# A change to a kernel

A Trainium2 kernel in Tile for eight cores. Each change is traced through the code before it is run; then its result is given, and at the end why.

## The inputs

From the reference program:

~~~python
D_MODEL = 1024
BATCH = 1
SEQ = 512
DEPTH = 2
CTX_LEN = 256
GRID_W = 64
N_EVEN = (DEPTH + 1) // 2
N_ODD = DEPTH // 2
EPS = 1e-6
M_HEADS = 4
M_HEAD_DIM = D_MODEL // M_HEADS
M_WIDTH = M_HEADS * M_HEAD_DIM
M_CHUNK = 128
M_CONV = 3
P_WINDOWS = (2, 4, 8, 16)
P_GROUPS = len(P_WINDOWS)
P_GROUP_DIM = D_MODEL // P_GROUPS
P_WIDTH = P_GROUPS * P_GROUP_DIM
AB_WIDTH = M_WIDTH + P_WIDTH
N_GATE = 4 * M_HEADS
GATE_OFF = 5 * M_WIDTH + 2 * P_WIDTH
AB_IN = GATE_OFF + N_GATE
A_HEADS = 16
A_KV_HEADS = 4
A_GROUP = A_HEADS // A_KV_HEADS
A_HEAD_DIM = D_MODEL // A_HEADS
A_WIDTH = A_HEADS * A_HEAD_DIM
A_KV_WIDTH = A_KV_HEADS * A_HEAD_DIM
A_WINDOW = 128
A_BLOCK = 128
A_BAND = A_BLOCK + 2 * A_WINDOW
ROPE_BASE = 10000.0
C_IN = 2 * A_WIDTH + 2 * A_KV_WIDTH
kernel_name = 'hybrid_mlstm_pool_swa_diffusion_trunk'
f32 = jnp.float32
_drawn_inputs = setup_float32
def setup_float32(seed: int = 0) -> dict:
    key = jax.random.key(0)
    ks = jax.random.split(key, 20)
    nrm = lambda k, shape, s: jax.random.normal(k, shape, f32) * s
    kg = jax.random.split(ks[9], 2)
    i_bias = nrm(kg[0], (N_EVEN, 2, M_HEADS), 0.1)
    f_bias = jnp.linspace(3.0, 6.0, M_HEADS, dtype=f32) + nrm(kg[1], (N_EVEN, 2, M_HEADS), 0.1)
    return {
        'x': nrm(ks[0], (BATCH, SEQ, D_MODEL), 1.0),
        'c': nrm(ks[1], (BATCH, D_MODEL), 1.0),
        'ctx': nrm(ks[2], (BATCH, CTX_LEN, D_MODEL), 1.0),
        'c_ctx': nrm(ks[3], (D_MODEL,), 1.0),
        'w_mod': nrm(ks[4], (DEPTH, D_MODEL, 3 * D_MODEL), 0.5 * D_MODEL ** -0.5),
        'b_mod': nrm(ks[5], (DEPTH, 3 * D_MODEL), 0.01),
        'g_pre': 1.0 + nrm(ks[6], (DEPTH, D_MODEL), 0.02),
        'g_post': 1.0 + nrm(ks[7], (DEPTH, D_MODEL), 0.02),
        'ab_w_in': nrm(ks[8], (N_EVEN, D_MODEL, AB_IN), D_MODEL ** -0.5),
        'ab_b_gate': jnp.stack([i_bias, f_bias], axis=2).reshape(N_EVEN, N_GATE),
        'ab_conv': nrm(ks[10], (N_EVEN, M_CONV, 2 * M_WIDTH), M_CONV ** -0.5),
        'ab_mnorm': 1.0 + nrm(ks[11], (N_EVEN, M_WIDTH), 0.02),
        'ab_pool_w': nrm(ks[12], (N_EVEN, P_GROUPS, P_GROUP_DIM, P_GROUP_DIM), P_GROUP_DIM ** -0.5),
        'ab_pool_scale': 1.0 + nrm(ks[13], (N_EVEN, P_WIDTH), 0.02),
        'ab_w_out': nrm(ks[14], (N_EVEN, AB_WIDTH, D_MODEL), AB_WIDTH ** -0.5),
        'c_w_in': nrm(ks[15], (N_ODD, D_MODEL, C_IN), D_MODEL ** -0.5),
        'c_sink': nrm(ks[16], (N_ODD, A_HEADS), 1.0),
        'c_w_out': nrm(ks[17], (N_ODD, A_WIDTH, D_MODEL), A_WIDTH ** -0.5),
    }
def setup_float32(seed=0):
    import zlib
    import numpy as np
    out = dict(_drawn_inputs(seed))
    spreads = {}
    factors = {'g_pre': 3.705, 'g_post': 7.055, 'ab_mnorm': 22.064, 'ab_pool_scale': 8.0, 'c_sink': 64.0}
    for name, (base, spread) in spreads.items():
        noise = np.random.default_rng([zlib.crc32(name.encode()), seed]).standard_normal(out[name].shape)
        drawn = base * np.exp(spread * noise) if base else spread * noise
        out[name] = __import__('jax').numpy.asarray(drawn.astype(out[name].dtype))
    for name, factor in factors.items():
        out[name] = (out[name] * factor).astype(out[name].dtype)
    return out
def setup_inputs():
    return {k: jnp.asarray(v).astype(jnp.bfloat16) for k, v in setup_float32(0).items()}
~~~

## The kernel

This version passes the check below. Parts that the changes do not touch are left out, as marked.

~~~python
from contextlib import ExitStack
import numpy as np
import ml_dtypes
import concourse.bass as bass
from concourse import mybir
from concourse.replica_groups import (
    PhysicalAddress,
    get_dma_mask_from_physical,
    logical_to_physical_core_id,
)
BF = mybir.dt.bfloat16
HF = mybir.dt.float16
F32 = mybir.dt.float32
AF = mybir.ActivationFunctionType
OP = mybir.AluOpType
ET = mybir.EngineType
AX = mybir.AxisListType
# ... lines 18 to 31 left out
def _tables():
    ta = np.zeros((8, 128, 160), np.float32)
    tg = np.zeros((8, 128, 1024), np.float32)
    tm = np.zeros((8, 128, 768), np.float32)
    tf = np.zeros((8, 128, 192), np.float32)
    for r in range(8):
# ... lines 38 to 46 left out
        for tap in range(3):
            src = (2 - 2 * hf, 1, 2 * hf)[tap]
            for a in range(2):
                for j in range(2):
                    ta[r, src * 16 + a * 8 + h * 2 + j, 144 + tap * 4 + a * 2 + j] = 1
# ... lines 52 to 71 left out
        for blk in range(2):
            for q in range(32):
                tq = (_qa(r), _qb(r))[blk] + q
                row = np.zeros(384)
                for R in range(8):
                    for i in range(32):
                        own = (_qa(R), _qb(R))[blk] + i
                        if abs(own - tq) > 128:
                            row[R * 32 + i] = -BIG
                        if R < 4:
                            oth = (_qa(R), _qb(R))[1 - blk] + i
                            if abs(oth - tq) > 128:
                                row[256 + R * 32 + i] = -BIG
                for i4 in range(4):
                    tm[r, i4 * 32 + q, blk * 384:(blk + 1) * 384] = row
        inv = 10000.0 ** (-np.arange(16) / 16.0)
        for blk in range(2):
            for q in range(32):
                tq = (_qa(r), _qb(r))[blk] + q
                ang = np.concatenate([(tq // 64) * inv, (tq % 64) * inv])
                c, s = np.cos(ang), np.sin(ang)
                for d in range(64):
                    sg = -s[d // 2] if d % 2 == 0 else s[d // 2]
                    for two in range(2):
                        tf[r, two * 64 + d, blk * 32 + q] = c[d // 2]
                        tf[r, two * 64 + d, 64 + blk * 32 + q] = sg
# ... lines 98 to 106 left out
    return ta.astype(f16), tg.astype(f16), tm.astype(bf16), tf
def _static():
    ident = np.eye(128)
# ... lines 110 to 112 left out
    sb = np.concatenate([ident, swap], 1).astype(np.float16)
    i = np.arange(128)
    le = (i[:, None] <= i[None, :]).astype(np.float32)
    ge = le.T.copy()
# ... lines 117 to 122 left out
    sf = np.concatenate(
        [ident, ident[::-1], le, ge, (1 - le) * BIG, (1 - ge) * BIG, sel, pair], 1
    ).astype(bf16)
    return sb, sf
def _peer(arm, r):
    pa = arm.pa
    log = arm.logical - arm.logical % 8 + r
    phys = logical_to_physical_core_id(log % 128, pa.node_id)
    q = PhysicalAddress.from_phys(phys, node_id=pa.node_id)
    mask = get_dma_mask_from_physical(pa.phys, q.phys)
    return dict(pid=q.pnc, routing_id=q.rid, dma_engine_mask=mask)
def _engines(arm, r):
    log = arm.logical - arm.logical % 8 + r
    phys = logical_to_physical_core_id(log % 128, arm.pa.node_id)
    q = PhysicalAddress.from_phys(phys, node_id=arm.pa.node_id)
    return bin(get_dma_mask_from_physical(q.phys, arm.pa.phys)).count("1")
def kernel(tc, ins, outs):
    nc = tc.nc
    V, A, T, S, Pl = nc.vector, nc.scalar, nc.tensor, nc.sync, nc.gpsimd
    SYNC = mybir.DependencyInfo(mybir.DependencyClass.Sync, mybir.DependencyReason.DATA)
    def after(inst, other):
        tc.add_manual_dep(inst.ins, other.ins.name, SYNC, reason="throttle")
# ... lines 145 to 152 left out
    NLE, EXPS = "natural_log_exp_and_others", "exp_and_others"
    with (
        tc.sbuf_pool(name="sb", bufs=1) as sb,
        tc.sbuf_pool(name="wk", bufs=2) as wk,
        tc.tile_pool(name="dr", bufs=1, space=bass.MemoryType.DRAM) as dr,
        tc.manual_schedule(engines={ET.SP, ET.Activation, ET.PE}),
        ExitStack() as phase,
    ):
        ps = phase.enter_context(tc.psum_pool(name="ps", bufs=4))
        ps2 = phase.enter_context(tc.psum_pool(name="ps2", bufs=2))
        def pst():
            return ps.tile([128, 512], F32, name="ps1", tag="ps1")
        def psh():
            return ps.tile([128, 1024], HF, name="ps1b", tag="ps1")
        def pst2():
            return ps2.tile([128, 2, 512], F32, name="psd", tag="psd")
        wz = sb.tile([128, 512], BF, name="wz")
        V.memset(wz[:], 0.0)
        def warm(n):
            pw = pst()
            for _ in range(n):
                T.matmul(pw[:], lhsT=wz[:, 0:128], rhs=wz[:], start=True, stop=True)
        WM = ins["w_mod"].rearrange("l (k p) c -> l p k c", p=128)
        wmods = [sb.tile([128, 8, 384], BF, name="wmod0", tag="wmod")]
        vrc = sb.tile([16, 128], BF, name="vrc")
        vrm = sb.tile([80, 128], BF, name="vrm")
        vrv = sb.tile([48, 128], BF, name="vrv")
        sbt = sb.tile([128, 1280], HF, name="sbt")
        S.dma_start(out=vrc[0:8, :], in_=ins["c"][0].rearrange("(k p) -> k p", p=128))
        A.dma_start(out=vrc[8:16, :], in_=ins["c_ctx"].rearrange("(k p) -> k p", p=128))
        S.dma_start(out=sbt[:, 0:256], in_=SBt[:, 0:256])
        S.dma_start(out=wmods[0][:], in_=WM[0])
        A.preload_act_table_set(NLE)
        A.dma_start(out=vrm[0:48, :], in_=ins["b_mod"].rearrange("l (k p) -> (l k) p", p=128))
        A.dma_start(out=vrm[48:64, :], in_=ins["g_pre"].rearrange("l (k p) -> (l k) p", p=128))
# ... lines 188 to 192 left out
        x16 = sb.tile([128, 8, 1024], BF, name="x16", tag="x16")
        xt = x16[:, 0:4, :]
        xn = x16[:, 4:8, :].bitcast(HF)
        X, C = ins["x"][0], ins["ctx"][0]
        S.dma_start(out=xt[:, 1, :], in_=X[bass.ds(128 + 128 * hf, 128), :])
        S.dma_start(out=xt[:, 2, :], in_=X[bass.ds(384 * hf, 128), :])
# ... lines 199 to 201 left out
        S.dma_start(out=xt[8:16, 3, :], in_=X[bass.ds(256 - 8 * hf, 8), :])
        S.dma_start(out=xt[:, 0, :], in_=C[bass.ds(128 * hf, 128), :])
        A.dma_start(out=vrv[:], in_=ins["ab_conv"][0].rearrange("t (c p) -> (t c) p", p=128))
        brow = sb.tile([1, 16], BF, name="brow")
        A.dma_start(out=brow[:], in_=ins["ab_b_gate"][:, :])
        tf = sb.tile([128, 192], F32, name="tf")
        Wi = ins["ab_w_in"][0].rearrange("(k p) c -> p k c", p=128)
        wv = sb.tile([128, 8, 272], BF, name="wv", tag="wv")
        wkk = sb.tile([128, 8, 256], BF, name="wkk", tag="wkk")
        wq = sb.tile([128, 8, 256], BF, name="wq", tag="wq")
        w16 = sb.tile([128, 8, 1024], BF, name="w16", tag="w16")
# ... lines 213 to 218 left out
        sf = sb.tile([128, 1024], F32, name="sf")
        sfb = sb.tile([128, 1024], BF, name="sfb", tag="PX")
        S.dma_start(out=sfb[:], in_=SFt[:])
        Pl.tensor_copy(sf[:], sfb[:])
        identf, Jf, LE, GE = (sf[:, i * 128:(i + 1) * 128] for i in range(4))
        maskX, maskY = sf[:, 512:640], sf[:, 640:768]
        Gm = sb.tile([128, 1024], HF, name="Gm")
        poolw = sb.tile([128, 2, 256], BF, name="poolw")
        rowv = sb.tile([1, 512], BF, name="rowv")
        woA = sb.tile([128, 8, 1024], BF, name="woA", tag="woA")
        woB = sb.tile([128, 8, 1024], BF, name="woB", tag="woB")
        WO = ins["ab_w_out"][0].rearrange("(k p) c -> p k c", p=128)
        CW = ins["c_w_in"][0].rearrange("(k p) c -> p k c", p=128)
        CO = ins["c_w_out"][0].rearrange("(gp two i d) c -> two d gp i c", gp=2, two=2, i=4)
        cwkv = sb.tile([128, 8, 512], BF, name="cwkv")
        tm = sb.tile([128, 768], BF, name="tm")
        sinkr = sb.tile([4, 4], BF, name="sinkr")
        ident = sbt[:, 0:128]
        swap = sbt[:, 128:256]
# ... lines 238 to 241 left out
        ones_b = sb.tile([128, 128], BF, name="ones_b")
# ... lines 243 to 245 left out
        def rsqrt(out, ss, n, p):
            A.activation(out, ss, AF.Ln, scale=1.0 / n, bias=epsc[0:p, :])
            A.activation(out, out, AF.Exp, scale=-0.5)
        warm(7)
        pcs_ = pst()
        T.matmul(pcs_[:, 0:16], lhsT=vrc[:], rhs=ident[0:16, 0:16], start=True, stop=True)
        e16 = sb.tile([128, 16], F32, name="e16")
        A.activation(e16[:], pcs_[:, 0:16], AF.Exp, scale=-1.0)
        V.tensor_scalar(e16[:], e16[:], 1.0, None, OP.add)
        V.reciprocal(e16[:], e16[:])
        cs = sb.tile([128, 8, 2], HF, name="cs")
        V.tensor_tensor(cs[:].rearrange("p k j -> p j k"), pcs_[:, 0:16].rearrange("p (j k) -> p j k", j=2),
                        e16[:].rearrange("p (j k) -> p j k", j=2), OP.mult)
        trig = []
        def mod_send(l):
            pm = pst()
# ... lines 262 to 274 left out
        def mod_finish(l, ev):
            md = sb.tile([128, 24, 2], F32, name=f"md{l}")
            V.tensor_tensor(
                md[:], ev[:].rearrange("p r (c j) -> p (r c) j", j=2),
                bmod[:, l, :].rearrange("p (c o) -> p c o", o=1).broadcast_to([128, 24, 2]), OP.add,
            )
            gs = sb.tile([128, 2, 8], F32, name=f"gs{l}")
            for j in range(2):
                V.scalar_tensor_tensor(gs[:, j, :], md[:, 8:16, j], 1.0, gpre[:, l * 8:(l + 1) * 8], OP.add, OP.mult)
# ... lines 284 to 286 left out
        pvt = pst()
        T.matmul(pvt[:, 0:64], lhsT=vrm[0:64, :], rhs=ident[0:64, 0:64], start=True, stop=True)
        vc = sb.tile([128, 64], F32, name="vc")
        A.copy(vc[:], pvt[:, 0:64])
        bmod = vc[:, 0:48].rearrange("p (l c) -> p l c", l=2)
        gpre = vc[:, 48:64]
        warm(6)
# ... lines 294 to 298 left out
        junk = sb.tile([128, 1024], BF, name="junk")
        junk2 = sb.tile([128, 1024], BF, name="junk2", tag="PY")
# ... lines 301 to 303 left out
        for t, p, eng in TT:
            if eng == 0:
                A.activation(junk[0:p, :], xt[0:p, t, :], AF.Square, accum_out=ss[0:p, t:t + 1])
            else:
                V.scalar_tensor_tensor(junk2[0:p, :], xt[0:p, t, :], 1.0, xt[0:p, t, :], OP.mult, OP.mult,
                                       accum_out=ss[0:p, t:t + 1])
            rsqrt(rs0[0:p, t:t + 1], ss[0:p, t:t + 1], 1024, p)
            V.tensor_scalar(xn[0:p, t, :], xt[0:p, t, :], rs0[0:p, t:t + 1], None, OP.mult)
            for k in range(8):
                dst = pT[k // 4][:, k % 4, :]
                if t < 3:
                    T.transpose(dst[:, OFF[t]:OFF[t] + 128], xn[:, t, k * 128:(k + 1) * 128], perm)
                else:
                    T.transpose(dst[:, 0:288].rearrange("p (a b) -> p a b", b=144)[:, :, 0:8],
                                xn[0:16, 3, k * 128:(k + 1) * 128], permh)
        pvt = pst()
        T.matmul(pvt[:, 64:76], lhsT=vrv[:], rhs=tb[0:48, 144:156], start=True, stop=True)
        cvw = sb.tile([128, 12], F32, name="cvw")
        A.copy(cvw[:], pvt[:, 64:76])
        md0, gs0 = mod_finish(0, ev0)
        KO = (0, 1, 6, 2, 3, 7, 4, 5)
        for k in KO:
            src = pT[k // 4][:, k % 4, :]
            for j, (lo, hi) in enumerate(((144, 408), (0, 136))):
                if k < 6:
                    V.tensor_scalar(hxT[:, k, lo:hi], src[:, lo:hi], gs0[:, j, k:k + 1], md0[:, k, j:j + 1], OP.mult, OP.add)
                else:
                    A.activation(hxT[:, k, lo:hi], src[:, lo:hi], AF.Identity, scale=gs0[:, j, k:k + 1], bias=md0[:, k, j:j + 1])
# ... lines 332 to 340 left out
        def conv(pp, dst, ci, j):
            wp, wm, wn = (cvw[:, tap * 4 + ci * 2 + j:tap * 4 + ci * 2 + j + 1] for tap in range(3))
            y1 = wk.tile([128, 400], F32, name="cy1", tag="cy1")
            A.activation(y1[:], pp[:, 1:401], AF.Identity, scale=wm)
            V.scalar_tensor_tensor(y1[:], pp[:, 0:400], wp, y1[:], OP.mult, OP.add)
            V.scalar_tensor_tensor(dst[:, j, 0:128], pp[:, 2:130], wn, y1[:, 0:128], OP.mult, OP.add)
            return V.scalar_tensor_tensor(dst[:, j, 128:384], pp[:, 146:402], wn, y1[:, 144:400], OP.mult, OP.add)
        warm(3)
        pvs = {t: pst() for t in (1, 2, 0)}
        for t in (1, 2, 0):
            for k in KO:
                T.matmul(pvs[t][:, 0:272], lhsT=hxT[:, k, OFF[t]:OFF[t] + 128], rhs=wv[:, k, :], start=k == 0, stop=k == 5)
            T.matmul(pvs[t][:, 256:272], lhsT=ones_b[0:1, :], rhs=brow[:], start=False, stop=True, skip_group_check=True)
            V.tensor_copy(g16[:, t, :], pvs[t][:, 256:272])
            A.copy(vown[:, t, 0:256], pvs[t][:, 0:256])
        gsel = sb.tile([128, 3, 4, 16], F32, name="gsel")
        g4 = sb.tile([128, 3, 4], F32, name="g4")
        V.tensor_tensor(
            gsel[:],
            g16[:].rearrange("p t (o c) -> p t o c", o=1).broadcast_to([128, 3, 4, 16]),
            tf[:, 128:192].rearrange("p (o f c) -> p o f c", o=1, f=4).broadcast_to([128, 3, 4, 16]),
            OP.mult,
        )
        V.tensor_reduce(g4[:], gsel[:], axis=AX.X, op=OP.add)
# ... lines 365 to 367 left out
        V.scalar_tensor_tensor(fab[:], g4v[:, :, :, 1], -1.0, g4v[:, :, :, 1], OP.mult, OP.min)
        A.activation(fab[:], fab[:], AF.Exp)
        A.activation(fab[:], fab[:], AF.Ln, bias=1.0)
# ... lines 371 to 385 left out
        wmods.append(sb.tile([128, 8, 384], BF, name="wmod1", tag="wmod"))
# ... lines 387 to 389 left out
        xres = sb.tile([96, 1024], BF, name="xres", tag="wv")
        qa = ((pid + 4) % 8) * 32
        S.dma_start(out=xres[0:32, :], in_=X[bass.ds(qa, 32), :])
        S.dma_start(out=xres[32:48, :], in_=C[bass.ds(pid * 16, 16), :])
        S.dma_start(out=xres[48:80, :], in_=X[bass.ds(256 + pid * 32, 32), :])
        S.dma_start(out=xres[80:96, :], in_=C[bass.ds(128 + pid * 16, 16), :])
        gp_ = sb.tile([128, 3, 2, 2], F32, name="gp")
# ... lines 397 to 406 left out
        for j in range(2):
            pk_ = pst()
# ... lines 409 to 416 left out
        Pl.memset(sbt[:, 256:1280], 0.0)
        for m in range(2):
            for o in range(2):
                for e in range(2):
                    c0 = 256 + m * 512 + (o * 2 + e) * 128 + o * 64
                    Pl.tensor_copy(sbt[e * 64:e * 64 + 64, c0:c0 + 64],
                                   sbt[e * 64:e * 64 + 64, m * 128 + e * 64:m * 128 + e * 64 + 64])
        S.dma_start(out=sinkr[:], in_=ins["c_sink"][0].rearrange("(g i) -> g i", i=4))
        S.dma_start(out=tm[:], in_=core_rows(TM))
        cwz = sb.tile([128, 8, 1024], BF, name="cwz", tag="x16")
        S.dma_start(out=cwkv[:], in_=CW[:, :, 1024:1536])
        for i in range(4):
            S.dma_start(out=cwz[:, 2 * i:2 * i + 2, :], in_=CW[:, 2 * i:2 * i + 2, 1536:2560])
        A.preload_act_table_set(EXPS)
        def q_half(j):
            pq_ = pst()
# ... lines 433 to 437 left out
        def ug_tile(t):
            pp = pst()
            for k in range(8):
                T.matmul(pp[:, 0:256], lhsT=hxT[:, k, OFF[t]:OFF[t] + 128], rhs=wug[:, k, :], start=k == 0, stop=k == 7)
            A.copy(ugo[:, t, :], pp[:, 0:256])
# ... lines 443 to 461 left out
        for d in range(2):
            V.tensor_tensor_scan(off[:, d, :], ones_f[:, 0:6], arr[:, 1, d, :], 0.0, OP.mult, OP.add)
        V.tensor_tensor(off[:], off[:], arr[:, 1], OP.subtract)
        pc = pst()
        offv = off[:].rearrange("p d c -> p (d c)")
        for g, mat in enumerate((LE, GE)):
            T.matmul(pc[:, g * 12:(g + 1) * 12], lhsT=mat, rhs=lf, start=True, stop=False)
            T.matmul(pc[:, g * 12:(g + 1) * 12], lhsT=ones_f[:], rhs=offv, start=False, stop=True)
        ug_tile(2)
        pp = pst()
# ... lines 472 to 476 left out
        A.copy(ugh[:], pp[0:16, 0:256])
# ... lines 478 to 489 left out
        V.tensor_tensor(ac[:], am[:, 0], am[:, 1], OP.add)
        pr = pst()
        T.matmul(pr[0:12, 0:128], lhsT=am[:, 0].rearrange("p d c -> p (d c)"), rhs=identf, start=True, stop=False)
        T.matmul(pr[0:12, 0:128], lhsT=am[:, 1].rearrange("p d c -> p (d c)"), rhs=Jf, start=False, stop=True)
        prow = pst()
        T.matmul(prow[:], lhsT=ones_b[0:1, :], rhs=rowv[:], start=True, stop=True)
        wrow = sb.tile([128, 512], F32, name="wrow")
        A.activation(wrow[:, 0:256], prow[:, 0:256], AF.Copy, scale=0.25)
        A.activation(wrow[:, 256:512], prow[:, 256:512], AF.Copy, scale=0.5)
        pooled = sb.tile([128, 2, 384], HF, name="pooled")
        for j in range(2):
            pp = pst()
            js = slice(j * 128, (j + 1) * 128)
# ... lines 503 to 507 left out
            A.copy(pooled[:, j, :], pp[:, 0:384])
# ... lines 509 to 512 left out
        pr2 = pst()
        T.matmul(pr2[0:1, 0:12], lhsT=R1[:, 127:128], rhs=identf[0:12, 0:12], start=True, stop=True)
# ... lines 515 to 518 left out
        def send_tile(t, msg, c0, eng):
            pt = psh()
            for f in range(2):
                T.transpose(pt[:, f * 128:(f + 1) * 128], yb[:, t, c0 + f * 128:c0 + (f + 1) * 128], perm)
            msgv = msg[:].rearrange("p s (f c) -> p s f c", c=48)
            if t == 0:
                o_ap = msgv[:, :, :, 32:48].rearrange("p s f c -> p f s c")
                i_ap = pt[:, 0:256].rearrange("p (f s c) -> p f s c", f=2, s=8)
            else:
                o_ap = msgv[:, (t - 1) * 4:t * 4, :, 0:32].rearrange("p s f c -> p f s c")
                i_ap = pt[:, 0:256].rearrange("p (f s c) -> p f s c", f=2, s=4)
            (V.tensor_copy if eng == 0 else A.copy)(o_ap, i_ap)
        def pg_tile(t):
            pp = pst()
            for k in range(8):
                T.matmul(pp[:, 0:256], lhsT=hxT[:, k, OFF[t]:OFF[t] + 128], rhs=wpg[:, k, :], start=k == 0, stop=k == 7)
            th = wk.tile([128, 256], F32, name="th", tag="th")
            A.activation(th[:], pp[:, 0:256], AF.Tanh, scale=0.5)
            V.scalar_tensor_tensor(th[:], th[:], 1.0, pp[:, 0:256], OP.add, OP.mult)
            Pl.tensor_tensor(spg[:, t, :], th[:], wrow[:, 256:512], OP.mult)
        def mix_tile(t):
            pm = pst()
            for j in range(2):
                T.matmul(pm[:, 0:256], lhsT=pooled[:, j, t * 128:(t + 1) * 128], rhs=poolw[:, j, :], start=j == 0, stop=j == 1)
            V.tensor_tensor(yb[:, t, 256:512], pm[:, 0:256], spg[:, t, :], OP.mult)
# ... lines 544 to 550 left out
        pr3 = pst()
# ... lines 552 to 559 left out
        mcol = pst()
        for d in range(2):
            for t in range(3):
                row = d * 6 + OWNPOS[d][t]
                T.matmul(Mb[:, d, t * 128:(t + 1) * 128],
                         lhsT=identf[0:12, row:row + 1].broadcast_to([12, 128]),
                         rhs=M[:, d, :], start=True, stop=True)
            T.matmul(mcol[:, d * 12:(d + 1) * 12], lhsT=M[:, d, :], rhs=identf[0:12, 0:12], start=True, stop=True)
# ... lines 568 to 571 left out
        for d in range(2):
            for t in range(3):
                pos = OWNPOS[d][t]
                V.tensor_tensor(fl[:, t, d:d + 1], Bc[:, d, pos:pos + 1],
                                mcol[:, d * 12 + d * 6 + pos:d * 12 + d * 6 + pos + 1], OP.add)
        A.activation(fl[:], fl[:], AF.Exp, scale=-1.0)
# ... lines 578 to 583 left out
        for i, t in enumerate((1, 2, 0)):
            V.scalar_tensor_tensor(dX[:, i, :], Mb[:, 0, t * 128:(t + 1) * 128], acol(0, OWNPOS[0][t]), maskX,
                                   OP.subtract, OP.add)
        for i, t in enumerate((2, 1, 0)):
            V.scalar_tensor_tensor(dY[:, i, :], Mb[:, 1, t * 128:(t + 1) * 128], acol(1, OWNPOS[1][t]), maskY,
                                   OP.subtract, OP.add)
        A.activation(WX[:, 0:1152].rearrange("p (b c) -> p b c", c=384)[:, :, 0:128], dX[:], AF.Exp, scale=-1.0)
        A.activation(WY[:, 128:1280].rearrange("p (b c) -> p b c", c=384)[:, :, 0:128], dY[:], AF.Exp, scale=-1.0)
        def wexp(W, o, d, pos, lo, hi):
            A.activation(W[:, o:o + hi - lo], Mb[:, d, lo:hi], AF.Exp, scale=-1.0, bias=acol(d, pos))
# ... lines 594 to 603 left out
        def a2a(dst, src):
            with tc.collective(replica_groups=G8, shared_outs=[dst[:]], sems=1) as cc:
                (rs,) = cc.sems
                inc = cc.remote_dma_broadcast_einops(dst[:], src[:], remote_sem=rs, rearrange="R P S F -> S P R F")
                trig.append(cc.last_trigger)
                cc.wait_inc(rs, inc, acquire=[dst[:]])
# ... lines 610 to 612 left out
        ogt = sb.tile([128, 3, 256], F32, name="ogt", tag="ogt")
        szw = sb.tile([128, 3, 256], F32, name="szw", tag="szw")
        def oz_tile(t):
            pp = pst()
            for k in range(8):
                T.matmul(pp[:], lhsT=hxT[:, k, OFF[t]:OFF[t] + 128], rhs=woz[:, k, :], start=k == 0, stop=k == 7)
            A.activation(ogt[:, t, :], pp[:, 0:256], AF.Tanh, scale=0.5)
            th = wk.tile([128, 256], F32, name="th", tag="th")
            A.activation(th[:], pp[:, 256:512], AF.Tanh, scale=0.5)
            V.scalar_tensor_tensor(th[:], th[:], 1.0, pp[:, 256:512], OP.add, OP.mult)
            Pl.tensor_tensor(szw[:, t, :], th[:], wrow[:, 0:256], OP.mult)
        PX = sb.tile([128, 1792], HF, name="PX", tag="PX")
        PY = sb.tile([128, 1280], HF, name="PY", tag="PY")
        ISC = 1.0 / 16.0
        def score(src, t, lo):
            sp = pst()
            for j in range(2):
                T.matmul(sp[:, lo:384], lhsT=src[:, j, t * 128:(t + 1) * 128], rhs=qT[:, j, lo:384], start=j == 0, stop=j == 1)
            return sp
        def pmul(Pb, W, o, sp, lo, hi):
            V.scalar_tensor_tensor(Pb[:, o:o + hi - lo], sp[:, lo:hi], ISC, W[:, o:o + hi - lo], OP.mult, OP.mult)
        oz_tile(0)
        sp = score(kT, 0, 0)
        pmul(PX, WX, 768, sp, 0, 384)
        pmul(PY, WY, 896, sp, 0, 384)
        sp = score(kT, 1, 128)
        pmul(PX, WX, 0, sp, 128, 384)
        pmul(PY, WY, 512, sp, 128, 256)
        oz_tile(1)
        sp = score(kT, 2, 128)
        pmul(PX, WX, 384, sp, 256, 384)
        pmul(PY, WY, 0, sp, 128, 384)
        sp = score(kP, 0, 0)
        pmul(PX, WX, 1152, sp, 0, 384)
        pmul(PY, WY, 256, sp, 128, 384)
        oz_tile(2)
        A.preload_act_table_set(NLE)
        sp = score(kP, 1, 128)
        pmul(PX, WX, 1536, sp, 128, 384)
        sp = score(kP, 2, 128)
        pmul(PX, WX, 512, sp, 128, 384)
# ... lines 654 to 662 left out
        }
        ev1 = mod_send(1)
        den = pst()
        accs = []
        for t in range(3):
            pa = pst()
            for d, (Bk, Pb) in enumerate(((XB, PX), (YB, PY))):
                n = len(Bk[t])
                for i, (o, vv, vt) in enumerate(Bk[t]):
                    T.matmul(den[:, t * 2 + d:t * 2 + d + 1], lhsT=Pb[:, o:o + 128], rhs=vv[:, vt, 256:257], start=i == 0, stop=i == n - 1)
                for i, (o, vv, vt) in enumerate(Bk[t]):
                    T.matmul(pa[:, d * 256:d * 256 + 256], lhsT=Pb[:, o:o + 128], rhs=vv[:, vt, 0:256], start=i == 0, stop=i == n - 1)
            accs.append(pa)
        nd = sb.tile([128, 3, 2], F32, name="nd")
        denv = den[:, 0:6].rearrange("p (t d) -> p t d", d=2)
        V.scalar_tensor_tensor(nd[:], denv, -1.0, fl[:], OP.mult, OP.max)
        V.tensor_tensor(nd[:], denv, nd[:], OP.max)
        V.reciprocal(nd[:], nd[:])
        s1 = sb.tile([128, 2, 3], F32, name="s1")
        hA = sb.tile([128, 3, 256], F32, name="hA", tag="wq")
        for t in range(3):
            A.activation(hA[:, t, :], accs[t][:, 0:256], AF.Copy, scale=nd[:, t, 0:1])
        for t in range(3):
            V.scalar_tensor_tensor(hA[:, t, :], accs[t][:, 256:512], nd[:, t, 1:2], hA[:, t, :], OP.mult, OP.add)
            V.scalar_tensor_tensor(hA[:, t, :], ogt[:, t, :], 1.0, hA[:, t, :], OP.add, OP.mult)
            A.activation(junk[:, 0:256], hA[:, t, :], AF.Square, accum_out=s1[:, 0, t:t + 1])
        rsqrt(s1[:, 1, :], s1[:, 0, :], 1024, 128)
        for t in range(3):
            V.scalar_tensor_tensor(yb[:, t, 0:256], hA[:, t, :], s1[:, 1, t:t + 1], szw[:, t, :], OP.mult, OP.mult)
            send_tile(t, msgM, 0, 0)
        a2a(rcvM, msgM)
        pvt2 = pst()
        T.matmul(pvt2[:, 0:16], lhsT=vrm[64:80, :], rhs=ident[64:80, 64:80], start=True, stop=True)
        gpost = sb.tile([128, 16], F32, name="gpost")
        A.copy(gpost[:], pvt2[:, 0:16])
        md1, gs1 = mod_finish(1, ev1)
        SEGS = ((0, 32, 0), (32, 48, 1), (48, 80, 0), (80, 96, 1))
        def spread(name, col):
            out = sb.tile([128, 8, 96], HF, name=name)
            ov = out[:].rearrange("p k (s c) -> p k s c", s=2)
            for j in range(2):
                src = col(j).rearrange("p (k o u) -> p k o u", o=1, u=1)
                lo, hi = ((0, 32), (32, 48))[j]
                Pl.tensor_copy(ov[:, :, :, lo:hi], src.broadcast_to([128, 8, 2, hi - lo]))
            return out
        gcol0 = sb.tile([128, 2, 8], F32, name="gcol0")
        for j in range(2):
            V.tensor_tensor(gcol0[:, j, :], md0[:, 16:24, j], gpost[:, 0:8], OP.mult)
        ggB = spread("ggB", lambda j: gcol0[:, j, :])
        gsB = spread("gsB", lambda j: gs1[:, j, :])
        shB = spread("shB", lambda j: md1[:, 0:8, j])
        xresT = sb.tile([128, 8, 96], HF, name="xresT")
        px = pst2()
        for k in range(8):
            T.matmul(px[:, k // 4, (k % 4) * 96:(k % 4 + 1) * 96], lhsT=xres[:, k * 128:(k + 1) * 128],
                     rhs=ident[0:96, 0:96], start=True, stop=True)
        A.copy(xresT[:].rearrange("p (a k) c -> p a k c", a=2), px[:, :, 0:384].rearrange("p a (k c) -> p a k c", k=4))
        po = pst2()
        def out_proj(rcv, w, first):
            for ct in range(8):
                for i in range(8):
                    hh_, f = i // 2, i % 2
                    T.matmul(po[:, ct // 4, (ct % 4) * 96:(ct % 4 + 1) * 96],
                             lhsT=w[:, i, ct * 128:(ct + 1) * 128],
                             rhs=rcv[:, 2 * hh_:2 * hh_ + 2, f * 48:(f + 1) * 48],
# ... lines 728 to 734 stand in the diff
        for i in range(4):
            g_q = S.dma_start(out=cwq[:, 2 * i:2 * i + 2, :], in_=CW[:, 2 * i:2 * i + 2, 0:1024])
            if i == 0:
                after(g_q, trig[-1])
        sq = sb.tile([128, 8, 96], BF, name="sq")
        t1 = sb.tile([128, 8, 96], HF, name="t1")
        x1 = sb.tile([128, 8, 96], HF, name="x1")
        zg = sb.tile([128, 8, 96], HF, name="zg")
        h1 = sb.tile([128, 8, 96], HF, name="h1")
        rB = sb.tile([128, 2, 96], HF, name="rB")
        lnt = sb.tile([128, 96], F32, name="lnt")
        def half(t, a):
            return t[:, a * 4:a * 4 + 4, :]
        def bck(row):
            return row.rearrange("p (o c) -> p o c", o=1).broadcast_to([128, 4, 96])
        def tok_rstd(dst):
            pss = pst()
            for k in range(8):
                T.matmul(pss[:, 0:96], lhsT=ones_b[:], rhs=sq[:, k, :], start=k == 0, stop=k == 7)
            A.activation(lnt[:], pss[:, 0:96], AF.Ln, scale=1.0 / 1024, bias=epsc[:])
            A.activation(dst, lnt[:], AF.Exp, scale=-0.5)
        for a in range(2):
            pv_ = po[:, a, 0:384].rearrange("p (k c) -> p k c", k=4)
            A.activation(half(sq, a), pv_, AF.Square)
            V.tensor_tensor(half(t1, a), pv_, half(ggB, a), OP.mult)
        tok_rstd(rB[:, 0, :])
        warm(7)
        for a in range(2):
            V.tensor_tensor(half(t1, a), half(t1, a), bck(rB[:, 0, :]), OP.mult)
            V.tensor_tensor(half(x1, a), half(t1, a), half(xresT, a), OP.add)
            A.activation(half(sq, a), half(x1, a), AF.Square)
        for a in range(2):
# ... lines 767 to 772 stand in the diff
                w_ = hi - lo
                V.tensor_tensor(
                    half(h1, a)[:, :, o:o + 2 * w_].rearrange("p k (s c) -> p k s c", s=2),
                    half(zg, a).rearrange("p k (s c) -> p k s c", s=2)[:, :, :, lo:hi],
                    half(shB, a).rearrange("p k (s c) -> p k s c", s=2)[:, :, :, lo:hi], OP.add)
        A.preload_act_table_set(EXPS)
        x1ab = sb.tile([128, 8, 64], HF, name="x1ab")
        Pl.tensor_copy(x1ab[:].rearrange("p k (s c) -> p k s c", s=2),
                       x1[:].rearrange("p k (s c) -> p k s c", s=2)[:, :, :, 0:32])
        cosT, sinT = tf[:, 0:64], tf[:, 64:128]
        def bc(t, n):
            return t.rearrange("p (o c) -> p o c", o=1).broadcast_to([128, n, 64])
        pk = pst()
        for j in range(2):
# ... lines 787 to 809 stand in the diff
        k2 = sb.tile([128, 2, 64], F32, name="k2")
# ... lines 811 to 819 stand in the diff
            T.matmul(pvv[0:96, 0:256], lhsT=h1[:, k, :], rhs=cwkv[:, k, 256:512], start=k == 0, stop=k == 7)
        V.tensor_copy(vb[:], pvv[0:96, 0:256])
        kA = sb.tile([128, 8, 2, 96], HF, name="kA", tag="PX")
        vD = dr.tile([3, 8, 32, 256], HF, name="vD")
        with tc.collective(replica_groups=G8, shared_outs=[kA[:], vD[:]], sems=2) as cc:
            inc = cc.remote_dma_broadcast_einops(kA[:], kb[:], remote_sem=cc.sems[0], repeat="R P j c -> S P R j c")
            inc2 = cc.remote_dma_broadcast_einops(vD[:], vb[:], remote_sem=cc.sems[1], repeat="R (k i) f -> S k R i f", sizes={"k": 3})
            cc.wait_inc(cc.sems[0], inc, acquire=[kA[:]])
            cc.wait_inc(cc.sems[1], inc2, acquire=[vD[:]])
        vt = sb.tile([128, 6, 256], HF, name="vt", tag="yb")
        vt_dma = S.dma_start(out=vt[:], in_=vD[:].rearrange("k (t r) i f -> (r i) (k t) f", t=2))
        cwo = sb.tile([128, 8, 1024], BF, name="cwo", tag="woB")
        for two in range(2):
            for gp in range(2):
# ... lines 834 to 960 stand in the diff
        V.tensor_copy(fa[:, 0, :], fin[:])
        with tc.collective(replica_groups=G8, shared_outs=[fa[:]], sems=1, alternate_barrier_sems=True) as cc:
            (rs,) = cc.sems
            for arm in tc.SwitchCoreId([ET.Pool]):
                r = arm.logical % 8
                if r:
                    cc.remote_dma(fa[:, r, :], fin[:], remote_sem=rs, **_peer(arm, 0))
                else:
                    cc.wait_entry_barrier(synchronizes=[fa[:]])
                    inc = 0
                    for q in range(1, 8):
                        inc += _engines(arm, q)
                    cc.wait_inc(rs, inc, acquire=[fa[:]])
        O = outs[0][0]
        for n in range(2):
            fs = slice(n * 512, (n + 1) * 512)
            q0 = n * 64
            e1, e2 = (S, A) if n == 0 else (A, S)
            e1.dma_start(out=O[256:512, fs].rearrange("(r p) d -> p r d", p=32), in_=fa[q0 + 32:q0 + 64, :, :])
            e2.dma_start(out=O[128:256, fs].rearrange("(r p) d -> p r d", p=32), in_=fa[q0:q0 + 32, 0:4, :])
            e2.dma_start(out=O[0:128, fs].rearrange("(r p) d -> p r d", p=32), in_=fa[q0:q0 + 32, 4:8, :])
~~~

## The check

Each version is built for the chip and then run in the instruction-level simulator with its race detector on. The run must end, and the outputs must be finite and agree with the reference within bounds. A version can fail by a data race, a semaphore race, a deadlock, NaN or inf, wrong values, a read of memory that it has not written, or a refusal by the build. The simulator fills memory that was never written with NaN and refuses most reads of bytes that still belong to an earlier tile. Tile gives a tile its slot at its first write; tiles of one tag take their slots in the order in which the code first writes them, while other ready work may be reordered; a deadlock over slots is found when the kernel is built.

## Change 1, to the kernel above

~~~diff
--- before.py
+++ after.py
@@ -728,7 +728,24 @@
                              start=first and ct % 4 == 0 and i == 0, stop=not first and i == 7,
                              skip_group_check=True)
         out_proj(rcvP, woB, True)
-        warm(8)
+        psk = pst()
+        T.matmul(psk[0:4, 0:4], lhsT=sinkr[:], rhs=ident[0:4, 0:4], start=True, stop=True)
+        skT = sb.tile([4, 4], F32, name="skT")
+        A.copy(skT[:], psk[0:4, 0:4])
+        gcol1 = sb.tile([128, 8], F32, name="gcol1")
+        V.tensor_tensor(gcol1[:], md1[:, 16:24, 0], gpost[:, 8:16], OP.mult)
+        gg1 = sb.tile([128, 512], F32, name="gg1", tag="ogt")
+        xr1 = sb.tile([128, 512], F32, name="xr1", tag="szw")
+        pgx = pst()
+        for k in range(8):
+            hp = slice((k // 4) * 64, (k // 4) * 64 + 64)
+            cs_ = slice((k % 4) * 128, (k % 4 + 1) * 128)
+            T.matmul(pgx[hp, cs_], lhsT=gcol1[:, k:k + 1].broadcast_to([128, 64]), rhs=identf, start=True, stop=True)
+        psk2 = pst()
+        T.matmul(psk2[:, 0:4], lhsT=sf[0:4, 768:896], rhs=skT[:], start=True, stop=True)
+        A.copy(gg1[:], pgx[:])
+        skc = sb.tile([128, 4], BF, name="skc")
+        A.copy(skc[:], psk2[:, 0:4])
         out_proj(rcvM, woA, False)
         warm(4)
         cwq = sb.tile([128, 8, 1024], BF, name="cwq", tag="w16")
@@ -767,6 +784,7 @@
             V.tensor_tensor(half(zg, a), half(x1, a), half(gsB, a), OP.mult)
         tok_rstd(rB[:, 1, :])
         warm(6)
+        pgx = pst()
         for a in range(2):
             V.tensor_tensor(half(zg, a), half(zg, a), bck(rB[:, 1, :]), OP.mult)
             for lo, hi, o in ((0, 32, 0), (32, 48, 64)):
@@ -787,23 +805,20 @@
             for k in range(8):
                 T.matmul(pk[:, j * 96:(j + 1) * 96], lhsT=cwkv[:, k, j * 128:j * 128 + 128], rhs=h1[:, k, :],
                          start=k == 0, stop=k == 7)
+        for k in range(8):
+            hp = slice((k // 4) * 64, (k // 4) * 64 + 64)
+            T.matmul(pgx[hp, (k % 4) * 128:(k % 4 + 1) * 128], lhsT=x1ab[:, k, :], rhs=ident, start=True, stop=True)
         kb = sb.tile([128, 2, 96], HF, name="kb")
         A.copy(kb[:], pk[:, 0:192].rearrange("p (j c) -> p j c", j=2))
+        A.copy(xr1[:], pgx[:])
         def proj8(dst, w, lo=0, hi=8):
             for j in range(lo, hi):
                 for k in range(8):
                     T.matmul(dst[:, j * 64:(j + 1) * 64], lhsT=w[:, k, j * 128:(j + 1) * 128],
                              rhs=h1[:, k, 0:64], start=k == 0, stop=k == 7)
-        def shuffle(dst, mat, src):
-            dv = dst.rearrange("p (gp ih e c) -> p gp ih e c", gp=2, ih=2, e=2)
-            sv_ = src.rearrange("p (gp two ih) c -> p gp two ih c", gp=2, two=2)
-            for e in range(2):
-                for o in range(2):
-                    T.matmul(dv[:, :, :, e, :], lhsT=mat[:, (o * 2 + e) * 128:(o * 2 + e + 1) * 128],
-                             rhs=sv_[:, :, o, :, :], start=o == 0, stop=o == 1)
-        pq = pst()
-        proj8(pq, cwq, 0, 1)
         pks = pst()
+        pq0 = pst()
+        proj8(pq0, cwq, 0, 1)
         for j in range(2):
             T.matmul(pks[:, j * 64:(j + 1) * 64], lhsT=swap, rhs=kb[:, j, 0:64], start=True, stop=True)
         k1 = sb.tile([128, 2, 64], F32, name="k1")
@@ -811,9 +826,9 @@
         V.tensor_tensor(k1[:], kb[:, :, 0:64], bc(cosT, 2), OP.mult)
         V.tensor_tensor(k2[:], pks[:, 0:128].rearrange("p (j c) -> p j c", j=2), bc(sinT, 2), OP.mult)
         V.tensor_tensor(kb[:, :, 0:64], k1[:], k2[:], OP.add)
-        proj8(pq, cwq, 1, 8)
+        proj8(pq0, cwq, 1, 4)
         qb = sb.tile([128, 8, 64], HF, name="qb")
-        A.activation(qb[:], pq[:].rearrange("p (j c) -> p j c", j=8), AF.Copy, scale=0.125)
+        A.activation(qb[:, 0:4, :], pq0[:, 0:256].rearrange("p (j c) -> p j c", j=4), AF.Copy, scale=0.125)
         vb = sb.tile([96, 256], HF, name="vb")
         pvv = pst()
         for k in range(8):
@@ -834,127 +849,134 @@
                 g_o = S.dma_start(out=cwo[two * 64:two * 64 + 64, gp * 4:gp * 4 + 4, :], in_=CO[two, :, gp])
                 if two + gp == 0:
                     after(g_o, vt_dma)
-        pqi = pst()
-        shuffle(pqi[:], sbt[:, 256:768], qb[:])
-        pqs = pst()
-        shuffle(pqs[:], sbt[:, 768:1280], qb[:])
+        phase.close()
+        psp = phase.enter_context(tc.psum_pool(name="psp", bufs=2))
+        pss_ = phase.enter_context(tc.psum_pool(name="pss", bufs=1))
+        pms = phase.enter_context(tc.psum_pool(name="pms", bufs=2))
+        def ms():
+            return pms.tile([128, 512], F32, name="ms", tag="ms")
+        def shuffle(dst, mat, src, n):
+            dv = dst.rearrange("p (gp ih e c) -> p gp ih e c", gp=n, ih=2, e=2)
+            sv_ = src.rearrange("p (gp two ih) c -> p gp two ih c", gp=n, two=2)
+            for e in range(2):
+                for o in range(2):
+                    T.matmul(dv[:, :, :, e, :], lhsT=mat[:, (o * 2 + e) * 128:(o * 2 + e + 1) * 128],
+                             rhs=sv_[:, :, o, :, :], start=o == 0, stop=o == 1)
         q12 = sb.tile([128, 2, 8, 64], F32, name="q12", tag="WX")
-        q1, q2 = q12[:, 0], q12[:, 1]
         qr = sb.tile([128, 2, 2, 4, 32], HF, name="qr")
-        V.tensor_tensor(q1[:], pqi[:].rearrange("p (j c) -> p j c", j=8), bc(cosT, 8), OP.mult)
-        V.tensor_tensor(q2[:], pqs[:].rearrange("p (j c) -> p j c", j=8), bc(sinT, 8), OP.mult)
-        for gp in range(2):
-            V.tensor_tensor(qr[:, gp].rearrange("p b i q -> p i b q"),
-                            q1[:, gp * 4:gp * 4 + 4, :].rearrange("p i (b q) -> p i b q", b=2),
-                            q2[:, gp * 4:gp * 4 + 4, :].rearrange("p i (b q) -> p i b q", b=2), OP.add)
-        pz = pst()
-        proj8(pz, cwz)
+        def rope_q(gp):
+            gs_ = slice(gp * 4, gp * 4 + 4)
+            pqi, pqs = ms(), ms()
+            shuffle(pqi[:, 0:256], sbt[:, 256:768], qb[:, gs_, :], 1)
+            shuffle(pqs[:, 0:256], sbt[:, 768:1280], qb[:, gs_, :], 1)
+            q1, q2 = q12[:, 0, gs_, :], q12[:, 1, gs_, :]
+            V.tensor_tensor(q1, pqi[:, 0:256].rearrange("p (j c) -> p j c", j=4), bc(cosT, 4), OP.mult)
+            V.tensor_tensor(q2, pqs[:, 0:256].rearrange("p (j c) -> p j c", j=4), bc(sinT, 4), OP.mult)
+            V.tensor_tensor(qr[:, gp].rearrange("p b i q -> p i b q"), q1.rearrange("p i (b q) -> p i b q", b=2),
+                            q2.rearrange("p i (b q) -> p i b q", b=2), OP.add)
+        sm = sb.tile([128, 8], F32, name="sm")
+        nm = sb.tile([128, 8], F32, name="nm")
+        sps, Pts, PTs, oas = {}, {}, {}, {}
+        on = sb.tile([128, 8, 64], HF, name="on")
+        y1 = sb.tile([128, 2, 4, 64], HF, name="y1")
         zb = sb.tile([128, 8, 64], HF, name="zb")
         zz = sb.tile([128, 2, 512], F32, name="zz", tag="WY")
         zth, zt = zz[:, 0], zz[:, 1]
-        A.activation(zth, pz[:], AF.Tanh, scale=0.5)
-        V.scalar_tensor_tensor(zb[:].rearrange("p j c -> p (j c)"), zth, 1.0, pz[:], OP.add, OP.mult)
-        pzi = pst()
-        shuffle(pzi[:], sbt[:, 256:768], zb[:])
-        A.activation(zt, pzi[:], AF.Copy, scale=0.5)
-        psk = pst()
-        T.matmul(psk[0:4, 0:4], lhsT=sinkr[:], rhs=ident[0:4, 0:4], start=True, stop=True)
-        skT = sb.tile([4, 4], F32, name="skT")
-        A.copy(skT[:], psk[0:4, 0:4])
-        psk2 = pst()
-        T.matmul(psk2[:, 0:4], lhsT=sf[0:4, 768:896], rhs=skT[:], start=True, stop=True)
-        skc = sb.tile([128, 4], BF, name="skc")
-        A.copy(skc[:], psk2[:, 0:4])
-        gcol1 = sb.tile([128, 8], F32, name="gcol1")
-        V.tensor_tensor(gcol1[:], md1[:, 16:24, 0], gpost[:, 8:16], OP.mult)
-        gg1 = sb.tile([128, 512], F32, name="gg1", tag="ogt")
-        xr1 = sb.tile([128, 512], F32, name="xr1", tag="szw")
-        pgx = pst2()
-        for k in range(8):
-            hp = slice((k // 4) * 64, (k // 4) * 64 + 64)
-            cs_ = slice((k % 4) * 128, (k % 4 + 1) * 128)
-            T.matmul(pgx[hp, 0, cs_], lhsT=gcol1[:, k:k + 1].broadcast_to([128, 64]), rhs=identf, start=True, stop=True)
-            T.matmul(pgx[hp, 1, cs_], lhsT=x1ab[:, k, :], rhs=ident, start=True, stop=True)
-        A.copy(gg1[:], pgx[:, 0, :])
-        A.copy(xr1[:], pgx[:, 1, :])
-        phase.close()
-        with (
-            tc.psum_pool(name="pa", bufs=3) as pa_,
-            tc.psum_pool(name="pt", bufs=1) as pt_,
-        ):
-            sm = sb.tile([128, 8], F32, name="sm")
-            nm = sb.tile([128, 8], F32, name="nm")
-            oall = pt_.tile([128, 512], F32, name="oall")
-            sps, Pts, PTs = {}, {}, {}
-            def scores(n):
-                g, blk = n // 2, n % 2
-                gp, par = g // 2, g % 2
-                prt = slice(par * 64, par * 64 + 64)
-                sp = sps[n] = pa_.tile([128, 2, 512], F32, name="sp", tag="sp")
-                lq = qr[prt, gp, blk].rearrange("p i q -> p (i q)")
-                b0, b1 = sp[:, 0, :], sp[:, 1, :]
-                mk = tm[:, blk * 384:(blk + 1) * 384]
-                ks = kA[prt, :, gp, blk * 32:96].rearrange("p r (s c) -> p s r c", c=32)
-                if blk == 0:
-                    ks = ks[:, ::2]
-                T.matmul(b0.rearrange("p (s r c) -> p s r c", s=2, r=8), lhsT=lq, rhs=ks, start=True, stop=True)
-                T.matmul(b0[:, 0:256], lhsT=ident, rhs=mk[:, 0:256], start=False, stop=True, skip_group_check=True)
-                T.matmul(b1[:, 0:128], lhsT=lq, rhs=kA[prt, 0:4, gp, (1 - blk) * 32:(2 - blk) * 32], start=True, stop=False)
-                T.matmul(b1[:, 0:128], lhsT=ident, rhs=mk[:, 256:384], start=False, stop=True)
-                T.matmul(b1[:, 128:129], lhsT=ident, rhs=skc[:, g:g + 1], start=True, stop=True)
-                sv = sp[:].rearrange("p a b -> p (a b)")[:, 0:641]
-                V.tensor_reduce(nm[:, n:n + 1], sv, axis=AX.X, op=OP.max, negate=True)
-                Pt = Pts[n] = wk.tile([128, 642], HF, name="Pt", tag="Pt")
-                A.activation(Pt[:, 0:641], sv, AF.Exp, bias=nm[:, n:n + 1], accum_out=sm[:, n:n + 1])
-            def turn(n):
-                ptp = pt_.tile([128, 640], HF, name="ptp", tag="ptp")
-                for c in range(5):
-                    T.transpose(ptp[:, c * 128:(c + 1) * 128], Pts[n][:, c * 128:(c + 1) * 128], ident)
-                PT = PTs[n] = wk.tile([128, 640], HF, name="PT", tag="PT")
-                V.tensor_copy(PT[:], ptp[:])
-            def values(n):
-                g, blk = n // 2, n % 2
-                vts = [blk * 2, blk * 2 + 1, 4, 5, (1 - blk) * 2]
-                for c in range(5):
-                    T.matmul(oall[:, n * 64:(n + 1) * 64], lhsT=PTs[n][:, c * 128:(c + 1) * 128],
-                             rhs=vt[:, vts[c], g * 64:(g + 1) * 64], start=c == 0, stop=c == 4)
-            for n in range(3):
-                scores(n)
-            for n in range(8):
-                turn(n)
-                if n + 3 < 8:
-                    scores(n + 3)
-                values(n)
-            A.preload_act_table_set(NLE)
-            V.reciprocal(sm[:], sm[:])
-            on = sb.tile([128, 8, 64], HF, name="on")
-            V.tensor_tensor(on[:], oall[:].rearrange("p (n d) -> p n d", n=8),
-                            sm[:].rearrange("p (n o) -> p n o", o=1).broadcast_to([128, 8, 64]), OP.mult)
-        ps = phase.enter_context(tc.psum_pool(name="ps", bufs=4))
-        poT = ps.tile([128, 1024], HF, name="ps1b", tag="ps1")
-        for g in range(4):
-            for blk in range(2):
-                c0 = ((g // 2) * 2 + blk) * 128
-                T.transpose(poT[(g % 2) * 64:(g % 2) * 64 + 64, c0:c0 + 128], on[:, g * 2 + blk, :], ident)
-        y1 = sb.tile([128, 2, 4, 64], HF, name="y1")
-        for gp in range(2):
+        def scores(n):
+            g, blk = n // 2, n % 2
+            gp, par = g // 2, g % 2
+            prt = slice(par * 64, par * 64 + 64)
+            sp = sps[n] = psp.tile([128, 2, 512], F32, name="sp", tag="sp")
+            lq = qr[prt, gp, blk].rearrange("p i q -> p (i q)")
+            b0, b1 = sp[:, 0, :], sp[:, 1, :]
+            mk = tm[:, blk * 384:(blk + 1) * 384]
+            ks = kA[prt, :, gp, blk * 32:96].rearrange("p r (s c) -> p s r c", c=32)
+            if blk == 0:
+                ks = ks[:, ::2]
+            T.matmul(b0.rearrange("p (s r c) -> p s r c", s=2, r=8), lhsT=lq, rhs=ks, start=True, stop=True)
+            T.matmul(b0[:, 0:256], lhsT=ident, rhs=mk[:, 0:256], start=False, stop=True, skip_group_check=True)
+            T.matmul(b1[:, 0:128], lhsT=lq, rhs=kA[prt, 0:4, gp, (1 - blk) * 32:(2 - blk) * 32], start=True, stop=False)
+            T.matmul(b1[:, 0:128], lhsT=ident, rhs=mk[:, 256:384], start=False, stop=True)
+            T.matmul(b1[:, 128:129], lhsT=ident, rhs=skc[:, g:g + 1], start=True, stop=True)
+            sv = sp[:].rearrange("p a b -> p (a b)")[:, 0:641]
+            V.tensor_reduce(nm[:, n:n + 1], sv, axis=AX.X, op=OP.max, negate=True)
+            Pt = Pts[n] = wk.tile([128, 642], HF, name="Pt", tag="Pt")
+            A.activation(Pt[:, 0:641], sv, AF.Exp, bias=nm[:, n:n + 1], accum_out=sm[:, n:n + 1])
+        def turn(n):
+            ptp = pss_.tile([128, 1024], HF, name="ptp", tag="ptp")
+            for c in range(5):
+                T.transpose(ptp[:, c * 128:(c + 1) * 128], Pts[n][:, c * 128:(c + 1) * 128], ident)
+            PT = PTs[n] = wk.tile([128, 640], HF, name="PT", tag="PT")
+            (A.copy if n % 2 else V.tensor_copy)(PT[:], ptp[:, 0:640])
+        def values(n):
+            g, blk = n // 2, n % 2
+            if n % 4 == 0:
+                oas[n // 4] = pss_.tile([128, 512], F32, name="oa", tag="oa")
+            oa = oas[n // 4]
+            vts = [blk * 2, blk * 2 + 1, 4, 5, (1 - blk) * 2]
+            for c in range(5):
+                T.matmul(oa[:, (n % 4) * 64:(n % 4 + 1) * 64], lhsT=PTs[n][:, c * 128:(c + 1) * 128],
+                         rhs=vt[:, vts[c], g * 64:(g + 1) * 64], start=c == 0, stop=c == 4)
+        def norm_o(gp):
+            s4 = slice(gp * 4, gp * 4 + 4)
+            V.reciprocal(sm[:, s4], sm[:, s4])
+            V.tensor_tensor(on[:, s4, :], oas[gp][:, 0:256].rearrange("p (n d) -> p n d", n=4),
+                            sm[:, s4].rearrange("p (n o) -> p n o", o=1).broadcast_to([128, 4, 64]), OP.mult)
+        def turn_o(gp):
+            poT = pss_.tile([128, 1024], HF, name="ptp", tag="ptp")
+            for n in range(4):
+                T.transpose(poT[(n // 2) * 64:(n // 2) * 64 + 64, (n % 2) * 128:(n % 2 + 1) * 128], on[:, gp * 4 + n, :], ident)
             V.tensor_tensor(
                 y1[:, gp].rearrange("p i (b q) -> p i b q", b=2),
-                poT[:, gp * 256:(gp + 1) * 256].rearrange("p (b i q) -> p i b q", b=2, i=4),
+                poT[:, 0:256].rearrange("p (b i q) -> p i b q", b=2, i=4),
                 zt[:, gp * 256:(gp + 1) * 256].rearrange("p (i b q) -> p i b q", i=4, b=2), OP.mult)
+        rope_q(0)
+        pq1 = ms()
+        proj8(pq1, cwq, 4, 8)
+        A.activation(qb[:, 4:8, :], pq1[:, 256:512].rearrange("p (j c) -> p j c", j=4), AF.Copy, scale=0.125)
+        scores(0)
+        scores(1)
+        rope_q(1)
+        pz = ms()
+        proj8(pz, cwz, 0, 3)
+        for n in range(8):
+            turn(n)
+            if n + 2 < 8:
+                scores(n + 2)
+            if n == 0:
+                proj8(pz, cwz, 3, 6)
+            elif n == 1:
+                proj8(pz, cwz, 6, 8)
+                A.activation(zth, pz[:], AF.Tanh, scale=0.5)
+                V.scalar_tensor_tensor(zb[:].rearrange("p j c -> p (j c)"), zth, 1.0, pz[:], OP.add, OP.mult)
+            elif n == 3:
+                pzi = ms()
+                shuffle(pzi[:], sbt[:, 256:768], zb[:], 2)
+                A.activation(zt, pzi[:], AF.Copy, scale=0.5)
+            elif n == 5:
+                turn_o(0)
+            values(n)
+            if n == 3:
+                norm_o(0)
+        A.preload_act_table_set(NLE)
+        norm_o(1)
+        pf = ms()
         fa = sb.tile([128, 8, 512], BF, name="fa", tag="woA")
         Pl.memset(fa[:], 0.0)
-        pf = pst()
-        for j in range(8):
-            for n in range(2):
-                T.matmul(pf[n * 64:n * 64 + 64, :], lhsT=y1[:, j // 4, j % 4, :], rhs=cwo[:, j, n * 512:(n + 1) * 512],
-                         start=j == 0, stop=j == 7)
+        def out1(gp):
+            for j in range(4 * gp, 4 * gp + 4):
+                for n in range(2):
+                    T.matmul(pf[n * 64:n * 64 + 64, :], lhsT=y1[:, j // 4, j % 4, :], rhs=cwo[:, j, n * 512:(n + 1) * 512],
+                             start=j == 0, stop=j == 7)
+        out1(0)
+        turn_o(1)
+        out1(1)
         fin = sb.tile([128, 512], BF, name="fin")
         s2 = sb.tile([128, 2], F32, name="s2")
         tf0 = sb.tile([128, 512], F32, name="tf0", tag="wkk")
         A.activation(junk[:, 0:512], pf[:], AF.Square, accum_out=s2[:, 0:1])
         V.tensor_tensor(tf0[:], pf[:], gg1[:], OP.mult)
-        pss = pst()
+        pss = ms()
         T.matmul(pss[:, 0:1], lhsT=sf[:, 896:1024], rhs=s2[:, 0:1], start=True, stop=True)
         rsqrt(s2[:, 1:2], pss[:, 0:1], 1024, 128)
         V.scalar_tensor_tensor(fin[:], tf0[:], s2[:, 1:2], xr1[:], OP.mult, OP.add)
~~~

### Trace

1. The hunks in order.
- Hunk 1 drops `warm(8)`. It moves the `psk`/`skT`/`psk2`/`skc` and `gcol1`/`gg1` work between the two `out_proj` calls, with `psk`, `pgx`, `psk2` on tag `ps1`. `gg1` and `xr1` keep tags `ogt` and `szw`.
- Hunk 2 makes a second `pgx` on `ps1`.
- Hunk 3 fills that `pgx` from `x1ab`, copies it to `xr1`, removes the old `shuffle`, and swaps the names `pks` and `pq0`.
- Hunk 4 projects heads 1 to 3 only into `pq0` and scales `qb[:, 0:4]`.
- Hunk 5 closes the PSUM pools earlier and opens `psp`, `pss_`, `pms`. Rope, gate, scores, values and output are split and interleaved.

2. Hunk 1, operands. `sinkr`, `ident`, `sf`, `identf`, `md1`, `gpost` are all produced above. `gcol1` is written by `V.tensor_tensor(gcol1[:], md1[:, 16:24, 0], ...)` before the matmuls broadcast it. For k=0 the output is partitions 0-63, columns 0-127; k=3 gives columns 384-511; k=4 gives partitions 64-127, columns 0-127; k=7 ends at column 511. All 128 x 512 are written before `A.copy(gg1[:], pgx[:])`.

3. Does the new PE work disturb the open sum in `po`? `po` was started by `out_proj(rcvP, woB, True)` and goes on in `out_proj(rcvM, ...)`. By the Trainium skill's PSUM page, a first matmul clears bits only in its own 2 KiB bank and written quadrants. `psk`, `pgx`, `psk2` are in pool `ps`, `po` in `ps2`, so the banks differ.

4. Can PE and Activation, both in code order, block one another here? PE: `psk`, eight `pgx`, `psk2`, `out_proj`. Activation: `skT`, `gg1`, `skc`. `psk2` needs `skT`, whose copy needs only `psk`. `pgx` needs `md1`, from `mod_send(1)`, issued well before. No edge runs backward.

5. Tags `ogt` and `szw`. The first write of `gg1` now precedes `out_proj(rcvM)`. The last printed reader of `ogt` is the `hA` line with `ogt[:, t, :]`, and of `szw` the `yb` line before `send_tile(t, msgM, 0, 0)`. Both come earlier in the code, and no later line names either tile. Closed.

6. Hunks 2 and 3, four `ps1` slots. First writes run `pk`, `pgx`, `pq0`, `pks`, `pvv`; the slot comes at the first write, so calling `pst()` early for `pgx` and `pks` costs nothing. `pvv` is the fifth and takes the slot of `pk`, freed by `A.copy(kb[:], ...)`, which stands before PE reaches `pvv`. `pq0` stays held across `pks`, and its last matmuls need no fifth slot.

7. `x1ab` is filled on Pool from `x1[..., 0:32]` before the transposing matmuls. `lhsT=x1ab[:, k, :]` is 128 x 64 and `rhs=ident` 128 x 128, both fp16, giving 64 x 128 in the same layout as `gg1`. `A.copy(xr1[:], pgx[:])` binds to the second `pgx`, fully written by k=0..7. Each matmul is a closed group.

8. Hunk 4. `proj8(pq0, cwq, 0, 1)` and `(1, 4)` write columns 0-255; the activation reads 0-255 into `qb[:, 0:4]`. Heads 4-7: `proj8(pq1, cwq, 4, 8)` writes j*64, columns 256-511, and the activation reads `pq1[:, 256:512]`. No unwritten column is read. `cwq` and `h1` are not overwritten in between.

9. Hunk 5, PSUM space. `psp` takes 2 x 2 banks, `pss_` one for `ptp` and one for `oa`, `pms` two: 4+2+2 = 8, the whole PSUM. Does anything still need the old pools? `kb`, `xr1`, `qb`, `vb` have been copied out in earlier lines, `po` was read for `t1` and `sq`, and the last `pss` now comes from `ms()`. No printed `pst()` follows `phase.close()`.

10. `shuffle` with n=1: 256 = 1*2*2*64, and the source has 4 = 1*2*2 heads. `dv[:, :, :, e, :]` and `sv_[:, :, o, :, :]` are both [128,1,2,64]. Output head is ih*2+e, plus 4gp from `gs_`, the index of the old full version. With n=2 for `zb` it is the old form.

11. `ms` slots, two: `pqi0`, `pqs0`, `pq1`, `pqi1`, `pqs1`, `pz`, `pzi`, `pf`, `pss`. `pq1` needs a Vector read of `pqi0`; `pqi1` needs that of `pqs0`; `pqs1` needs the `qb[:, 4:8]` activation, which Activation reaches before exp 0. `pz` needs `q1` of gp 1. `pzi` at n=3 takes the slot of `pqs1`. `pf` takes that of `pz`, read at n=1. `pss` takes that of `pzi`, read at n=3, while `pf` lives on. At most two are live.

12. Loop, n=0: `turn(0)` transposes `Pts[0]`, Vector copies PT, `scores(2)` takes the `sp` slot freed by exp 0, and its `Pt` slot is freed by turn 0. n=1: Activation has exp 2, then the PT 1 copy, then exp 3, then `zth`. Exp 2 needs only PE work ahead of `turn(1)`. `scores(3)` needs exp 1, already past.

13. n=3, a middle trip: Activation has exp 4, PT 3 copy, exp 5, `zt`. PT 3 reuses the slot of PT 1, freed by `values(1)`, which PE ran in trip 1. `zb` depends on `zth` and `pz`; `proj8` has written columns 0-191, 192-383, 384-511 in three pieces. `values(3)` completes `oas[0]`, then `norm_o(0)` reads its 256 columns. Trip 4's new `oa` waits for that Vector read, which depends on nothing later.

14. n=5: is the single `ptp` slot a cycle? Order on PE: turn 5, scores 7, `turn_o(0)`, values 5, turn 6. `poT` waits for the PT 5 copy on Activation, placed before exp 7 and behind exp 6; exp 6 needs scores 6 from trip 4. PT 5 takes PT 3's slot after `values(3)`. Turn 6 then waits for the `y1` multiply, which needs `zt` of trip 3. All earlier. n=7 issues no scores and ends with `values(7)`.

15. Does `scores(4)` at n=2 have its `qr[:, 1]`? `rope_q(1)` stands before the loop and writes it. Scores 0 to 3 read gp 0 only.

16. `turn_o`: `on[:, gp*4+n]` has g = 2gp + n//2, blk = n%2; partition (n//2)*64 and column (n%2)*128 agree with the old placing, and columns 0-255 are all written on both halves. `norm_o` inverts `sm[:, 0:4]` after exps 0-3; the other accumulator columns are disjoint.

17. `pf`: `out1(0)` starts j=0 for partitions 0-63 and 64-127, separate quadrants; `turn_o(1)` writes the `ptp` bank in between; `out1(1)` continues with j=4..7, stop at 7. The Trainium skill says a 2-byte transpose clears its own bank's bits, and `pf` is another bank. `y1[:, 1]` is written by `turn_o(1)` before `out1(1)`.

18. Activation tables: Tanh falls under EXPS, and the Trainium skill lists tanh in `exp_and_others`. NLE is loaded after the last Exp and PT copy and before the final Ln and Exp of `rsqrt`. `Pl.memset(fa[:], 0.0)` on tag `woA` follows `out_proj(rcvM, woA, ...)`. SBUF tiles do not grow.

19. Weighing. The riskiest new access is the shared single `ptp` slot used by `turn_o(0)` in the middle of the loop. It closes with `zt` at n=3 and with the PT 5 copy standing ahead of exp 7. The next is the `pf` sum interrupted by `turn_o(1)`, closed by the separate banks. No fault was found; the forecast is a pass, with residual risk in builder rules for the moved pools.

Verdict before the run: it passes the check (chance of passing: 87 in 100).

### Result

The version passed the check.

## Why change 1 passed

A near version read memory that it had not written, or went out of bounds:

~~~text
concourse.bass_interp.WorkerFailure: Worker process crashed during simulation: 1 (exit code 1), 2 (exit code 1), 3 (exit code 1), 4 (exit code 1), 5 (exit code 1), 6 (exit code 1), 7 (exit code 1), 8 (exit code 1)
Worker 1 raised RuntimeError: Attempt to read data for psum tensor ms_4348 (id: 74) accessed memory that's potentially conflicting with
- ms_4335 (line 857, id: 72)
(The other workers' errors are in this exception's `raised`, and on stderr.)
~~~

From that version to this one:

~~~diff
--- before.py
+++ after.py
@@ -934,5 +934,5 @@
         pq1 = ms()
         proj8(pq1, cwq, 4, 8)
-        A.activation(qb[:, 4:8, :], pq1[:, 0:256].rearrange("p (j c) -> p j c", j=4), AF.Copy, scale=0.125)
+        A.activation(qb[:, 4:8, :], pq1[:, 256:512].rearrange("p (j c) -> p j c", j=4), AF.Copy, scale=0.125)
         scores(0)
         scores(1)
~~~

The easiest place to break is the query projection, now split over two PSUM tiles. `proj8` places block j (128 weight columns, two heads of 64) at `dst[:, j * 64:(j + 1) * 64]`, an index that does not restart in the second tile. `proj8(pq0, cwq, 0, 1)` and `proj8(pq0, cwq, 1, 4)` fill columns 0-255, and `pq0[:, 0:256]` is read. `proj8(pq1, cwq, 4, 8)` fills columns 256-511 of a fresh `ms` tile, and here the reader is `pq1[:, 256:512]`, exactly those bytes.

The near version differs only in reading `pq1[:, 0:256]`, which no matmul wrote in `pq1`. With `pms` at `bufs=2`, first writes run `pqi`, `pqs`, `pq1`, so `pq1` takes the slot of the `pqi` of `rope_q(0)`, whose shuffle had filled columns 0-255. The message reports a read for `ms_4348` meeting bytes of `ms_4335`. The pair is likely `pq1` and that `pqi`; the ids 74 and 72 leave one tile between them, which fits `pqs`.

The deciding rule is the simulator's, seen in the message: bytes of a reused slot stay the earlier tile's until the new tile writes them. The column numbers come from the code.

The trace in hindsight. The forecast was right. Step 8 decided it: it set columns 256-511 written by `proj8(pq1, cwq, 4, 8)` against the slice `pq1[:, 256:512]`, the line in which the near version differs. Step 11's `ms` slot order also recounts correctly and accounts for the likely pair in the message. A slip, in step 1: "swaps the names `pks` and `pq0`"; the hunk renames `pq` to `pq0` and puts the `pst()` call of `pks` first. Another, in steps 1, 8 and 10, is to call the index j a head: `A_HEAD_DIM` is 64 and `proj8` takes 128 weight columns for each j, so each j holds two heads; the column ranges counted there still stand. The pass settles step 19's doubt about builder rules for the moved pools, and the `ptp` order of step 14 in the simulator; a chip run was not run.

To carry over. When one projection is split over two tiles, compare the columns the writer's absolute index reaches in the second tile with the slice its reader takes; in a reused slot the unwritten columns still belong to the earlier tile.
